# A change to a kernel

A Trainium2 kernel in raw Bass. Each change is traced through the code before it is run; then its result is given, and at the end why.

## The inputs

From the reference program:

~~~python
D_MODEL = 1024
BATCH = 1
SEQ = 256
DEPTH = 2
CHUNK = 64
N_MIXERS = 2
LRU_WIDTH = D_MODEL
LRU_BLOCKS = 8
LRU_BLOCK = LRU_WIDTH // LRU_BLOCKS
CONV_WIDTH = 4
LRU_C = 8.0
FOX_HEADS = 16
FOX_HEAD_DIM = D_MODEL // FOX_HEADS
Q_BLOCK = 2 * CHUNK
D_FF = 7 * D_MODEL // 2
N_EXPERTS = 8
TOP_K = 2
RMS_EPS = 1e-6
N_LRU = (DEPTH + 1) // 2
N_FOX = DEPTH // 2
N_DENSE = (DEPTH + 1) // 2
N_MOE = DEPTH // 2
kernel_name = "hybrid_rglru_fox_moe_trunk"
_drawn_inputs = setup_inputs
def setup_inputs(seed: int = 0) -> dict:
    key = jax.random.key(seed)
    ks = jax.random.split(key, 24)
    f32 = jnp.float32
    nrm = lambda k, shape, s: jax.random.normal(k, shape, f32) * s
    D = D_MODEL
    u = jax.random.uniform(ks[8], (N_LRU, LRU_WIDTH), f32, minval=0.9, maxval=0.999)
    a0 = u ** (1.0 / LRU_C)
    log_lambda = jnp.log(a0) - jnp.log1p(-a0)
    return {
        "x": nrm(ks[0], (BATCH, SEQ, D), 1.0),
        "norm_mix": 1.0 + nrm(ks[1], (DEPTH, D), 0.01),
        "norm_ffn": 1.0 + nrm(ks[2], (DEPTH, D), 0.01),
        "lru_w_in": nrm(ks[3], (N_LRU, D, 2 * LRU_WIDTH), D ** -0.5),
        "lru_conv_w": nrm(ks[4], (N_LRU, CONV_WIDTH, LRU_WIDTH), CONV_WIDTH ** -0.5),
        "lru_conv_b": nrm(ks[5], (N_LRU, LRU_WIDTH), 0.01),
        "lru_w_a": nrm(ks[6], (N_LRU, LRU_BLOCKS, LRU_BLOCK, LRU_BLOCK), LRU_BLOCK ** -0.5),
        "lru_b_a": nrm(ks[7], (N_LRU, LRU_WIDTH), 0.01),
        "lru_w_x": nrm(ks[9], (N_LRU, LRU_BLOCKS, LRU_BLOCK, LRU_BLOCK), LRU_BLOCK ** -0.5),
        "lru_b_x": nrm(ks[10], (N_LRU, LRU_WIDTH), 0.01),
        "lru_log_lambda": log_lambda,
        "lru_w_out": nrm(ks[11], (N_LRU, LRU_WIDTH, D), LRU_WIDTH ** -0.5),
        "fox_w_in": nrm(ks[12], (N_FOX, D, 4 * D + FOX_HEADS), D ** -0.5),
        "fox_b_f": jax.random.uniform(ks[13], (N_FOX, FOX_HEADS), f32, minval=1.0, maxval=6.0),
        "fox_q_gain": 1.0 + nrm(ks[14], (N_FOX, FOX_HEAD_DIM), 0.01),
        "fox_k_gain": 1.0 + nrm(ks[15], (N_FOX, FOX_HEAD_DIM), 0.01),
        "fox_w_out": nrm(ks[16], (N_FOX, D, D), D ** -0.5),
        "ffn_w_gate": nrm(ks[17], (N_DENSE, D, D_FF), D ** -0.5),
        "ffn_w_up": nrm(ks[18], (N_DENSE, D, D_FF), D ** -0.5),
        "ffn_w_down": nrm(ks[19], (N_DENSE, D_FF, D), D_FF ** -0.5),
        "moe_router": nrm(ks[20], (N_MOE, D, N_EXPERTS), D ** -0.5),
        "moe_w_gate": nrm(ks[21], (N_MOE, N_EXPERTS, D, D_FF), D ** -0.5),
        "moe_w_up": nrm(ks[22], (N_MOE, N_EXPERTS, D, D_FF), D ** -0.5),
        "moe_w_down": nrm(ks[23], (N_MOE, N_EXPERTS, D_FF, D), D_FF ** -0.5),
    }
def setup_inputs(seed=0):
    import zlib
    import numpy as np
    out = dict(_drawn_inputs(seed))
    spreads = {}
    factors = {'lru_b_a': 8.0, 'lru_b_x': 4.031, 'fox_q_gain': 4.012, 'fox_k_gain': 4.042}
    for name, (base, spread) in spreads.items():
        noise = np.random.default_rng([zlib.crc32(name.encode()), seed]).standard_normal(out[name].shape)
        drawn = base * np.exp(spread * noise) if base else spread * noise
        out[name] = __import__('jax').numpy.asarray(drawn.astype(out[name].dtype))
    for name, factor in factors.items():
        out[name] = (out[name] * factor).astype(out[name].dtype)
    return out
~~~

## The kernel

This version passes the check below. Parts that the changes do not touch are left out, as marked.

~~~python
from contextlib import ExitStack
import concourse.bass as bass
from concourse import mybir
P = 128
D = 1024
KT = D // P
T = 256
TT = T // P
F = 3584
CW = 512
UK = 4
FC = F // CW
H = 16
HD = D // H
E = 8
# ... lines 16 to 23 left out
FFN_UNITS = FC * 6
# ... lines 25 to 29 left out
PAIR_UNITS = 2 * FFN_UNITS
# ... lines 31 to 39 left out
AX_X = mybir.AxisListType.X
def base(c):
    return 0 if c == 0 else 4 + 6 * (c - 1)
def down(c):
    return base(c + 1) + 4 if c < FC - 1 else FFN_UNITS - 2
# ... lines 45 to 62 stand in the diff
        steps = range(PAIR_U[p])
        stage("G", p, steps)
        if p:
            stage("D", p - 1, range(0, 2))
# ... lines 67 to 73 stand in the diff
HEAVY = [i for i, unit in enumerate(TABLE) if unit[0] == 0]
def at(count, per, i):
    return count if i is None else i * per + count
# ... lines 77 to 82 left out
class Group:
    def __init__(self, i, ahead=0):
        self.i, self.ahead, self.m0 = i, ahead, N_MOE + ahead * PAIR_UNITS
    def units(self, n):
        return at(self.m0 + n, PAIR_UNITS, self.i)
    def nth(self, n, per=1):
        return at(per * self.ahead + n, per, self.i)
    def twice(self, n):
        return at(2 * self.ahead + n, 2, self.i)
    def col(self, later=0):
        return at(2 * (self.ahead + later), 2, self.i)
    def unit(self, kind, job, p, n):
        return PLACE[kind, job, p, n % PAIR_U[p]]
    def landed(self, i):
        per = PER_SLOT[slot(i)]
        return at(16 * (LANDED[i] + self.ahead * per), 16 * per, self.i)
    def split(self, n):
# ... lines 100 to 106 stand in the diff
NC = 2 * E
def hybrid_trunk(nc, x, norm_mix, norm_ffn, lru_w_in, lru_conv_w, lru_conv_b, lru_w_a, lru_b_a, lru_w_x, lru_b_x,
                 lru_log_lambda, lru_w_out, fox_w_in, fox_b_f, fox_q_gain, fox_k_gain, fox_w_out, ffn_w_gate,
                 ffn_w_up, ffn_w_down, moe_router, moe_w_gate, moe_w_up, moe_w_down, out):
    with ExitStack() as ctx:
        def sem(name):
            return ctx.enter_context(nc.semaphore(name))
        def sb(name, shape, dt=F32, where=None):
            return (where or ctx).enter_context(nc.sbuf_tensor(name, shape, dt))
        ps = ctx.enter_context(nc.psum_tensor("ps", [P, 8, CW], F32))
# ... lines 117 to 122 left out
        whi = sb("whi", [P, HR, UK * CW], F32R)
        X = sb("X", [P, TT, D])
        with ExitStack() as r3:
# ... lines 126 to 131 stand in the diff
        junk = rows3[:, TT * D:]
        hT_hi = sb("hT_hi", [P, KT, T], F32R)
        hT_lo = sb("hT_lo", [P, KT, T], F32R)
        ident = sb("ident", [P, P])
        ident_r = sb("ident_r", [P, P], F32R)
        upper = sb("upper", [P, P])
        ones = sb("ones", [P, P])
        mask = sb("mask", [P, T])
        mask_r = sb("mask_r", [P, T], F32R)
# ... lines 141 to 149 left out
        rstd = sb("rstd", [P, 8])
        mhalf = sb("mhalf", [P, H])
        PAR_CONVW, PAR_CONVB, PAR_BA, PAR_BX, PAR_LAM, PAR_MIX, PAR_FFN = 0, 32, 40, 48, 56, 64, 80
        GAIN = [PAR_MIX, PAR_FFN, PAR_MIX + KT, PAR_FFN + KT]
# ... lines 154 to 165 left out
        ids = sb("ids", [P, NC + 1], I32)
# ... lines 167 to 183 left out
        with ExitStack() as a3:
# ... lines 185 to 187 left out
            kT = sb("kT", [P, KT, T], where=a3)
            sg = [sb(s, [P, TT, CW], where=a3) for s in ("sg_a", "sg_b")]
# ... lines 190 to 197 stand in the diff
            sb("aT_home", [P, 4 * D], where=a4)
            hn_hi = sb("hn_hi", [P, TT, D], F32R, where=a4)
            hn_lo = sb("hn_lo", [P, TT, D], F32R, where=a4)
            with ExitStack() as g4:
                gb = sb("gb", [P, D], where=g4)
            gt = sb("gt", [P, 2 * CW], where=a4)
            gl = sb("gl", [P, CW], where=a4)
            S = sb("S", [P, TT, 2 * P], F32R, where=a4)
            ST = sb("ST", [P, 2, T], F32R, where=a4)
            tk = sb("tk", [P, 12, TT, E], where=a4)
# ... lines 208 to 211 left out
            vals = sb("vals", [P, 6, E], where=a4)
# ... lines 213 to 215 left out
            cols = sb("cols", [P, 2 * TT, 2], where=a4)
            weight = sb("weight", [P, 2], where=a4)
# ... lines 218 to 220 left out
        xg_hi, xg_lo = (h[:, 0:D].rearrange("p (k s) -> p k s", s=P) for h in (hTf_hi, hTf_lo))
        y_hi = (hTf_hi[:, D:2 * D], yl_hi[:])
        y_lo = (hTf_lo[:, D:2 * D], yl_lo[:])
# ... lines 224 to 234 left out
        lo_done = sem("lo_done")
        used = sem("used")
        x_in, par_in, wax_in, small_in, gb_in = (sem(s) for s in ("x_in", "par_in", "wax_in", "small_in", "gb_in"))
        consts, pow_done, gx_done = sem("consts"), sem("pow_done"), sem("gx_done")
        par_T, xn_T, gate_r, gate_i, f_mm, f_cum, f_T, qk_T, scored, probs_T, pv_done, o_T, routed, slotted = (
# ... lines 240 to 244 left out
        f_silu, f_ahi, squared, f_exp, fT_hi_done, qk_done, v_done, g_sig, exped, pT_done, o_hi, w_exp, hn_hi_done = (
            sem(s) for s in ("f_silu", "f_ahi", "squared", "f_exp", "fT_hi_done", "qk_done", "v_done", "g_sig",
                             "exped", "pT_done", "o_hi", "w_exp", "hn_hi_done"))
        chain, par_done, ms_done, xn_done, h_lo, conv_done, lam_neg, lam_done, small_lo, m2_done, z_done, z_lo = (
            sem(s) for s in ("chain", "par_done", "ms_done", "xn_done", "h_lo", "conv_done", "lam_neg", "lam_done",
                             "small_lo", "m2_done", "z_done", "z_lo"))
        x_done, f_act, f_alo, f_neg, f_log, f_negF, fT_lo_done, ssq_done, qn_done, nmax = (
            sem(s) for s in ("x_done", "f_act", "f_alo", "f_neg", "f_log", "f_negF", "fT_lo_done", "ssq_done",
                             "qn_done", "nmax"))
        o_done, o_lo, hn_done, hn_lo_done, picked, w_diff, listed, counted, edges, qkg_done, const_r = (
            sem(s) for s in ("o_done", "o_lo", "hn_done", "hn_lo_done", "picked", "w_diff", "listed", "counted",
                             "edges", "qkg_done", "const_r"))
        m_T, m_TS, m_gat = (sem(s) for s in ("m_T", "m_TS", "m_gat"))
        m_scat = [sem(f"m_scat{j}") for j in range(2)]
        m_yhi, m_silu, m_thi, m_ST, m_xh = (sem(s) for s in ("m_yhi", "m_silu", "m_thi", "m_ST", "m_xh"))
        m_ylo, m_acc, m_act, m_tlo, m_S, m_xl, m_col, m_fin = (
            sem(s) for s in ("m_ylo", "m_acc", "m_act", "m_tlo", "m_S", "m_xl", "m_col", "m_fin"))
# ... lines 262 to 268 stand in the diff
        def swiglu_units(gate, up, dn):
            def d(c):
# ... lines 271 to 302 left out
        def _(sp):
            for t in range(TT):
                sp.dma_start(X[:, t], x[0, t * P:(t + 1) * P, :]).then_inc(x_in, 16)
            for load in par_loads[4:]:
                sp.dma_start(*load).then_inc(par_in2, 16)
            for n, (w, rows, col) in enumerate(front_units()):
                if n == RR:
                    sp.wait_ge(used, 1)
                elif n > RR:
                    sp.wait_ge(lo_done, n - RR)
                sp.dma_start(raw[:, n % RR].rearrange("p (k n) -> p k n", k=UK), unit_of(w, rows, col)
                             ).then_inc(landed[n % RR], 16)
                if n == 4:
# ... lines 316 to 324 stand in the diff
                                                       "o (k p) n -> p (o k) n", p=P)
                    if group is OPENING and i == 0:
                        sp.wait_ge(lo_done, N_MOE - 1)
                        sp.wait_ge(used, N_MOE)
                    if group is not OPENING or last_in_slot(i) >= 0:
                        sp.wait_ge(used, group.units(last_in_slot(i) + 1))
                    sp.dma_start(ring[:, slot(i)].rearrange("p (k n) -> p k n", k=tiles), src
                                 ).then_inc(arrived[slot(i)], 16)
            sp.wait_ge(listed, 1)
            pair_loads(OPENING)
            pair_loads(SECOND)
            sp.wait_ge(counted, 1)
# ... lines 337 to 389 left out
        def _(act):
# ... lines 391 to 416 left out
            def transposed_hi(r, ks=range(KT)):
                for k in ks:
                    act.wait_ge(xn_T, 4 * r + k // 2 + 1)
                    nc.scalar.activation(hT_hi[:, k], ps[:, T_BANK0[r] + k // 2, (k % 2) * T:(k % 2 + 1) * T], ACT.Copy,
                                         scale=par[:, GAIN[r] + k:GAIN[r] + k + 1]).then_inc(h_hi, 1)
# ... lines 422 to 513 left out
            for cc in range(5):
# ... lines 515 to 528 left out
                if 1 <= cc <= 4:
# ... lines 530 to 533 left out
                    nc.scalar.activation(dst.rearrange("p c t -> p (c t)"),
                                         ps[:, 2 * q:2 * q + 2].rearrange("p b n -> p (b n)"), ACT.Copy,
                                         scale=qkg[:, q // 2:q // 2 + 1]).then_inc(qk_done, 1)
                if cc == 4:
                    for t in range(TT):
                        nc.scalar.activation(V[:, t, 0:CW], ps[:, bank + t], ACT.Copy,
                                             scale=rstd[:, 4 + t:5 + t]).then_inc(v_done, 1)
# ... lines 541 to 609 left out
            outputs_T_hi(2, 3)
            transposed_hi(3, LEFT)
# ... lines 612 to 631 stand in the diff
                nc.scalar.activation(y_hi[job], both(0) if job == 0 else ps[:, 2], ACT.Copy,
                                     scale=weight[:, job:job + 1]).then_inc(m_yhi, 1)
            def silu(group, p):
                act.wait_ge(used, group.units(group.unit("G", 0, p, -1) + 1))
                nc.scalar.activation(gt[:, 0:PAIR_W[p]], both(4, PAIR_W[p]), ACT.Silu).then_inc(m_silu, 1)
            def act_T_hi(group, p):
                bank = T_BANK[p > 0]
                act.wait_ge(m_T, group.nth(p + 1, PAIRS))
                nc.scalar.activation(aT_hi[:, p % 2].rearrange("p a s -> p (a s)")[:, 0:PAIR_W[p]],
                                     both(bank, PAIR_W[p]), ACT.Copy).then_inc(m_thi, 1)
            def light_silu(group, p):
                n = PAIR_W[p] // 2
                act.wait_ge(used, group.units(group.unit("G", 1, p, -1) + 1))
                nc.scalar.activation(gl[:, 0:n], ps[:, 6, 0:n], ACT.Silu).then_inc(l_silu, 1)
            def light_T_copy(group, p):
                act.wait_ge(l_T, group.nth(p + 1, PAIRS))
                nc.scalar.activation(light_T(p), light_T_bank(p), ACT.Copy).then_inc(l_copied, 1)
            def selection_T(group):
                act.wait_ge(m_TS, group.nth(1))
                if group is not OPENING:
                    act.wait_ge(m_scat[1], group.nth(0))
                nc.scalar.activation(ST[:].rearrange("p j t -> p (j t)"), ps[:, 0], ACT.Copy)
                nc.scalar.activation(weight[:], ps[:, 1, 0:6:3], ACT.Copy).then_inc(m_ST, 1)
            def gathered(group, following):
                gathered_hi(following)
                hi_to(PAIR_UNITS - 1, group)
                nxt[0] = 0
                hi_to(HEAVY[0], following)
                gathered_lo(following)
# ... lines 661 to 671 stand in the diff
                        act_T_hi(group, 0)
                        hi_to(unit("G", 0, 1, 0) + 3, group)
                        light_T_copy(group, 0)
                    hi_to(unit("G", 1, p, -1) + 3, group)
# ... lines 676 to 698 left out
            pair(OPENING, SECOND)
            pair(SECOND, Group(0, 2))
            act.wait_ge(counted, 1)
            loops = act.value_load(nblk_i[0:1, 0:1], min_val=LOOPS, max_val=LOOPS_MAX)
            with act.Fori(0, loops) as n:
# ... lines 704 to 714 stand in the diff
            def tokens_unit(m, b, src, k0, tiles, dst, first, last, steps=range(UK), between=None):
                pe.wait_ge(lo_done, at(m, FFN_UNITS, b))
                for k in steps:
                    for t in range(tiles):
                        hi, lo = src(k0 + k, t)
# ... lines 720 to 724 left out
                    if k == UK - 1:
                        ins.then_inc(used, 1)
# ... lines 727 to 736 left out
            def weights_unit(m, bank, half, columns=range(4)):
                pe.wait_ge(lo_done, m)
                for c in columns:
                    dst = ps[:, bank + c // 2, (c % 2) * T:(c % 2 + 1) * T]
                    for k in range(UK):
                        kk = half * UK + k
                        wh, wl = (w[:, m % n, k * CW + c * P:k * CW + (c + 1) * P] for w, n in ((whi, HR), (wlo, LR)))
                        mm(dst, wh, hT_hi[:, kk], start=half == 0 and k == 0 and c % 2 == 0, stop=False,
                           skip_group_check=True)
                        mm(dst, wh, hT_lo[:, kk], start=False, stop=False, skip_group_check=True)
                        ins = mm(dst, wl, hT_hi[:, kk], start=False, stop=half == 1 and k == UK - 1,
                                 skip_group_check=True)
# ... lines 749 to 929 left out
            def values(*rounds):
                for r in rounds:
# ... lines 932 to 934 left out
                    for a in range(4):
# ... lines 936 to 940 left out
                        ins = mm(dst, pT[:, r % 2, a], V[:, kt, vs], start=r % 3 == 0 and a == 0, stop=kt == qt,
                                 skip_group_check=True)
# ... lines 943 to 1027 left out
            def keep_busy(count):
                for n in range(count):
                    mm(ps[:, 4 + n % 2], ident_r[:], hT_hi[:, 0:2].rearrange("p k t -> p (k t)"), start=True,
                       stop=True)
            def router(ks):
                for k in ks:
                    pe.wait_ge(h_lo, 24 + k + 1)
                    for t in range(TT):
                        hi, lo = of_hT(k, t)
                        for n, a in enumerate((hi, lo)):
                            ins = mm(ps[:, 7, t * 2 * E:(t + 1) * 2 * E], a, rw2[:, k],
                                     start=t == 0 and k == 0 and n == 0, stop=k == KT - 1 and n == 1,
                                     skip_group_check=True)
# ... lines 1041 to 1045 left out
            stream_transposes(3, 1)
            keep_busy(3)
            router(RIGHT).then_inc(routed, 1)
# ... lines 1049 to 1079 stand in the diff
                for job in range(2):
                    for t in range(TT):
                        mm(ps[:, 0, job * T + t * P:job * T + (t + 1) * P], S[:, t, job * P:(job + 1) * P],
                           ident_r[:], start=job == 0 and t == 0, stop=True, skip_group_check=True)
# ... lines 1084 to 1090 left out
            def act_transposes(group, p):
                bank = T_BANK[p > 0]
                pe.wait_ge(m_act, group.nth(p + 1, PAIRS))
# ... lines 1094 to 1097 left out
            def light_transposes(group, p):
                pe.wait_ge(l_act, group.nth(p + 1, PAIRS))
                for a in range(PAIR_W[p] // P // 2):
                    ins = nc.tensor.transpose(ps[:, 3, a * P:(a + 1) * P], paired_rows(gl, a), ident[:])
# ... lines 1102 to 1119 stand in the diff
                pe.wait_ge(lo_done, group.split(HEAVY.index(i)))
                for k in range(tiles):
                    hi, lo = src(k)
                    for h in range(width // CW):
                        cols = slice(k * width + h * CW, k * width + (h + 1) * CW)
# ... lines 1125 to 1127 left out
                ins.then_inc(used, 1)
            def light_unit(group, i, src, bank, first, last):
                tiles, width = UK * CW // TABLE[i][4], TABLE[i][4]
                half = width // 2
                pe.wait_ge(arrived[slot(i)], group.landed(i))
                for k in range(tiles):
                    for g in range(2):
                        cols = slice(k * width + g * half, k * width + (g + 1) * half)
                        ins = mm(ps[g * HD:(g + 1) * HD, bank, 0:half], src(k), ring[:, slot(i), cols],
                                 start=first and k == 0, stop=last and k == tiles - 1, skip_group_check=True)
                ins.then_inc(used, 1)
# ... lines 1139 to 1146 left out
            def down_unit(group, job, p, n):
                i = group.unit("D", job, p, n)
                edge = (p == 0 and n == 0, p == PAIRS - 1 and n == PAIR_U[p] - 1)
                if job == 0:
                    heavy_unit(group, i, lambda k: (aT_hi[:, p % 2, 2 * n + k], aT_lo[:, p % 2, 2 * n + k]), 0, *edge)
                else:
# ... lines 1153 to 1164 stand in the diff
                            pe.wait_ge(m_ST, group.nth(1))
                            act_transposes(group, 0)
                        half_unit(group, "G", job, p, n)
                        if p == 1 and n == 0 and job == 0:
                            if group is not OPENING:
                                pe.wait_ge(m_acc, group.twice(2))
                            light_transposes(group, 0)
                    if p == 0:
                        if group is not OPENING:
                            pe.wait_ge(m_ylo, group.twice(0))
                            pe.wait_ge(m_ST, group.nth(0))
                            scatter(0)
                    else:
                        for job, n in turns(range(0, 2)):
                            if n == 0:
                                pe.wait_ge((m_tlo, l_copied)[job], group.nth(p, PAIRS))
                            down_unit(group, job, p - 1, n)
                    for job, n in turns(range(PAIR_U[p])):
                        if p and n == 0 and job == 1:
                            pe.wait_ge(l_act, group.nth(p, PAIRS))
                        if n == 0 and job == 0:
                            pe.wait_ge(m_silu, group.nth(p + 1, PAIRS))
                        half_unit(group, "U", job, p, n)
                        if p == 0 and n == 1 and job == 0:
                            pe.wait_ge(*((m_col, 1) if group is OPENING else (m_acc, group.twice(1))))
# ... lines 1190 to 1199 left out
                                act_transposes(group, p)
                pe.wait_ge(l_copied, group.nth(PAIRS, PAIRS))
# ... lines 1202 to 1222 stand in the diff
            loops = pe.value_load(nblk_i[0:1, 0:1], min_val=LOOPS, max_val=LOOPS_MAX)
            with pe.Fori(0, loops) as n:
                pair(Group(n, 2), Group(n, 3))
# ... lines 1226 to 1237 stand in the diff
            links = [0]
            def mark(ins):
# ... lines 1240 to 1243 left out
            def link(ins):
                mark(ins)
                settle()
            nxt = [1]
            def lo_to(n, group=None):
                if group is None:
                    while nxt[0] <= min(n, N_MOE - 1):
                        m = nxt[0]
                        dve.wait_ge(hi_done, m)
                        if m >= LR:
                            dve.wait_ge(used, m - LR + 1)
                        nc.vector.tensor_tensor(wlo[:, m % LR], raw[:, m % RR], whi[:, m % HR].bitcast(F32),
                                                ALU.subtract).then_inc(lo_done, 1)
                        nxt[0] += 1
                    return
                while nxt[0] < FFN_UNITS and HEAVY[nxt[0]] <= n:
                    q, i = nxt[0], HEAVY[nxt[0]]
                    dve.wait_ge(hi_done, group.split(q))
                    nc.vector.tensor_tensor(lows[:, slot(i)], ring[:, slot(i)],
                                            whi[:, 1 + q % SPLIT].bitcast(F32), ALU.subtract).then_inc(lo_done, 1)
                    nxt[0] += 1
# ... lines 1265 to 1326 left out
            for ch in range(2):
                lo_to(2 * ch + 3)
                cs = range(4 * ch, 4 * ch + 4)
                for w in range(CONV):
                    for c in cs:
                        src = xpad[:, c, w:w + T]
                        scale = par[:, PAR_CONVW + 8 * w + c:PAR_CONVW + 8 * w + c + 1]
# ... lines 1334 to 1502 left out
            def outputs_T_lo(*rounds):
                for r in rounds:
                    dve.wait_ge(o_hi, r + 1)
                    nc.vector.tensor_tensor(oT_lo[:, 2 * r:2 * r + 2].rearrange("p k t -> p (k t)"), ps[:, O_BANKS[r]],
                                            oT_hi[:, 2 * r:2 * r + 2].rearrange("p k t -> p (k t)").bitcast(F32),
                                            ALU.subtract).then_inc(o_lo, 1)
# ... lines 1509 to 1521 left out
            lo_to(N_FOXOUT)
            outputs_T_lo(0, 1)
            lo_to(N_FOXOUT + 1)
            outputs(2)
# ... lines 1526 to 1534 stand in the diff
            rank = tk[:, 1]
            for t in range(TT):
                ins = nc.vector.tensor_scalar(rank[:, t], iota[:, 0:E], -1.0, float(E + 1), ALU.mult, ALU.add)
            link(ins)
            link(nc.vector.tensor_tensor(order[:], iota[:, 0:E].unsqueeze(2).to_broadcast([P, E, E]),
# ... lines 1540 to 1558 left out
            link(nc.vector.tensor_reduce(tk[:, 2].rearrange("p t e -> p (t e)"),
                                         above.rearrange("p t e f -> p (t e) f"), AX_X, ALU.add))
            nc.vector.tensor_scalar(tk[:, 9], tk[:, 2], 1.5, None, ALU.is_lt).then_inc(picked, 1)
            nc.vector.tensor_scalar(tk[:, 3], tk[:, 2], 0.0, None, ALU.is_equal)
# ... lines 1563 to 1572 stand in the diff
                                             order[:].unsqueeze(1).to_broadcast([P, n, E, E]), ALU.mult))
                link(nc.vector.tensor_reduce(ranked[:, rows].rearrange("p v r -> p (v r)"),
                                             prod[:, rows].rearrange("p v r e -> p (v r) e"), AX_X, ALU.add))
            def in_pairs(a):
# ... lines 1577 to 1591 stand in the diff
            settle()
            link(nc.vector.tensor_tensor(order[:], srt[:, 1].unsqueeze(1).to_broadcast([P, E, E]),
# ... lines 1594 to 1616 stand in the diff
                link(nc.vector.reciprocal(tv[:, 5], tv[:, 4]))
                link(nc.vector.tensor_tensor(tv[:, 6], tv[:, 3], tv[:, 5], ALU.mult))
                nc.vector.tensor_tensor(tk[:, 7], tk[:, 3], bc(tv[:, 5]), ALU.mult)
                link(nc.vector.tensor_tensor(tk[:, 8], tk[:, 6], bc(tv[:, 6]), ALU.mult))
                link(nc.vector.tensor_tensor(vals[:, 2:4], tk[:, 7], tk[:, 8], ALU.add))
                by_rank(slice(2, 4))
                nc.vector.tensor_copy(cols[:, TT:2 * TT], ranked[:, 2:4, 0:E:BOTH]).then_inc(m_col, 1)
            def expert_lists():
                for v in range(4):
                    nc.vector.tensor_copy(in_pairs(tab[:, v, 0:E]), by_size(ranked[:, v]))
                for v in range(2, 4):
                    nc.vector.tensor_copy(in_pairs(tab[:, v, E:NC]), by_size(ranked[:, v])).then_inc(m_acc, 1)
                nc.vector.tensor_scalar(tab[:, 0:2, E:NC:2], ranked[:, 0:2, 0:BOTH], -float(P), None, ALU.add)
                nc.vector.tensor_scalar(tab[:, 0:2, E + 1:NC:2], ranked[:, 0:2, BOTH:E], -float(HD), None, ALU.add)
                nc.vector.tensor_copy(in_pairs(ids[:, E:NC]), by_size(ranked[:, 4]))
                nc.vector.tensor_scalar(srt[:, 0], vals[:, 5], float(P) + 0.5, None, ALU.is_gt)
                link(nc.vector.tensor_scalar(srt[:, 1], vals[:, 5], float(HD) + 0.5, None, ALU.is_gt))
                link(nc.vector.tensor_reduce(cnt, srt[:], AX_X, ALU.add))
                link(nc.vector.tensor_scalar(cnt[:, 1:2], cnt[:, 1:2], -float(BOTH), None, ALU.add))
                link(nc.vector.tensor_tensor(cnt[:, 0:1], cnt[:, 0:1], cnt[:, 1:2], ALU.max))
                nc.vector.tensor_scalar(nblk_i[:], cnt[:, 0:1], float(LOOPS), None, ALU.add).then_inc(counted, 1)
# ... lines 1638 to 1648 left out
            def y_to_lo(job, count):
                dve.wait_ge(m_yhi, count)
                nc.vector.scalar_tensor_tensor(out=y_lo[job], in0=both(0) if job == 0 else ps[:, 2],
                                               scalar=weight[:, job:job + 1], in1=y_hi[job].bitcast(F32),
                                               op0=ALU.mult, op1=ALU.subtract).then_inc(m_ylo, 1)
            def accumulate(j, group):
                dve.wait_ge(m_scat[j], group.nth(0))
                xj = X[:, :, j * CW:(j + 1) * CW]
                nc.vector.tensor_tensor(xj, ps[:, 2 * j:2 * j + 2], xj, ALU.add).then_inc(m_acc, 1)
            def product(group, p):
                n, bank = PAIR_W[p], 4
                dve.wait_ge(used, group.units(group.unit("U", 0, p, -1) + 1))
                dve.wait_ge(m_silu, group.nth(p + 1, PAIRS))
                nc.vector.tensor_tensor(gt[:, 0:n], gt[:, 0:n], both(bank, n), ALU.mult).then_inc(m_act, 1)
            def act_T_lo(group, p):
                n, bank = PAIR_W[p], T_BANK[p > 0]
                dve.wait_ge(m_thi, group.nth(p + 1, PAIRS))
                nc.vector.tensor_tensor(aT_lo[:, p % 2].rearrange("p a s -> p (a s)")[:, 0:n], both(bank, n),
                                        aT_hi[:, p % 2].rearrange("p a s -> p (a s)")[:, 0:n].bitcast(F32),
                                        ALU.subtract).then_inc(m_tlo, 1)
            def light_product(group, p):
                n = PAIR_W[p] // 2
                dve.wait_ge(used, group.units(group.unit("U", 1, p, -1) + 1))
# ... lines 1672 to 1679 stand in the diff
                nxt[0] = 0
                lo_to(HEAVY[0], following)
                light_rows(following)
# ... lines 1683 to 1698 stand in the diff
                        if group is not OPENING:
                            dve.wait_ge(m_acc, group.twice(0))
                            accumulate(0, group)
                        if following is not None:
# ... lines 1703 to 1713 left out
                    else:
# ... lines 1715 to 1718 left out
                        lo_to(unit("D", 1, p - 1, 3) + 2, group)
                        act_T_lo(group, p)
                if following is None:
                    lo_to(PAIR_UNITS - 1, group)
# ... lines 1723 to 1728 stand in the diff
            pair(SECOND, Group(0, 2))
            dve.wait_ge(counted, 1)
            loops = dve.value_load(nblk_i[0:1, 0:1], min_val=LOOPS, max_val=LOOPS_MAX)
            with dve.Fori(0, loops) as n:
# ... lines 1733 to 1745 stand in the diff
                    xj = X[:, t, j * CW:(j + 1) * CW]
                    nc.vector.tensor_tensor(xj, ps[:, 4 + 2 * j + t], xj, ALU.add).then_inc(m_fin, 1)
# ... lines 1748 to 1768 left out
~~~

## The check

Each version is built for the chip and then run in the instruction-level simulator with its race detector on. The run must end, and the outputs must be finite and agree with the reference within bounds. A version can fail by a data race, a semaphore race, a deadlock, NaN or inf, wrong values, a read of memory that it has not written, or a refusal by the build. The simulator fills memory that was never written with NaN and refuses most reads of bytes that still belong to an earlier tile. The race detector takes semaphore waits and drains, with what follows from them, as order. Queue order serves between TensorE's matmuls and transposes, except in the row-tile case below; on another engine it does not order a compute instruction's write after an earlier compute instruction's read, whatever the distance. It also counts as data races, when nothing orders them, two engines on one PSUM bank and 32-partition quadrant, reads included; two matmuls from different row tiles of one tiling mode into one bank and quadrant; and two Pool instructions in which different Q7 cores both read or both write the same 16 partitions, the cores being counted from each operand's start partition. A wait on an engine's compute instruction covers its earlier compute instructions. Most reads of SBUF or PSUM bytes last written under another tensor's name are refused, padding included.

## Change 1, to the kernel above

~~~diff
--- before.py
+++ after.py
@@ -45,18 +45,18 @@
 PAIRS = 4
 PAIR_W = [2 * CW, 2 * CW, 2 * CW, CW]
 PAIR_U = [w // CW * 2 for w in PAIR_W]
-def turns(steps):
+def turns(steps, jobs=(1, 0)):
     for b in range(0, len(steps), RUN):
-        for job in (1, 0):
+        for job in jobs:
             for n in steps[b:b + RUN]:
                 yield job, n
 def pair_table():
     units, place = [], {}
-    def stage(kind, p, steps):
+    def stage(kind, p, steps, jobs=(1, 0)):
         width = D if kind == "D" else PAIR_W[p]
         tiles = UK * CW // width
         row, col = (p * 2 * UK, 0) if kind == "D" else (0, p * 2 * CW)
-        for job, n in turns(steps):
+        for job, n in turns(steps, jobs):
             place[kind, job, p, n] = len(units)
             units.append((job, "GUD".index(kind), row + n * tiles, col, width))
     for p in range(PAIRS):
@@ -67,7 +67,7 @@
         stage("U", p, steps)
         if p:
             stage("D", p - 1, range(2, PAIR_U[p - 1]))
-    stage("D", PAIRS - 1, range(PAIR_U[PAIRS - 1]))
+    stage("D", PAIRS - 1, range(PAIR_U[PAIRS - 1]), (0, 1))
     assert len(units) == PAIR_UNITS == len(place)
     return units, place
 TABLE, PLACE = pair_table()
@@ -100,7 +100,7 @@
         return at(N_MOE + self.ahead * FFN_UNITS + n, FFN_UNITS, self.i)
 def freed(q):
     return HEAVY[q - SPLIT] + 1 - (PAIR_UNITS if q < SPLIT else 0)
-LIGHT_DONE = PLACE["D", 1, PAIRS - 1, PAIR_U[PAIRS - 1] - 1] + 1
+HEAVY_DONE = PLACE["D", 0, PAIRS - 1, PAIR_U[PAIRS - 1] - 1] + 1
 OPENING, SECOND = Group(0), Group(0, 1)
 BOTH = E // 2
 LOOPS, LOOPS_MAX = BOTH - 3, E - 3
@@ -126,6 +126,7 @@
             rows3 = sb("rows3", [P, 3 * D], where=r3)
         with ExitStack() as l3:
             yl_hi, yl_lo = (sb(s, [P, CW], F32R, where=l3) for s in ("yl_hi", "yl_lo"))
+            sb("yl_gap", [P, D], where=l3)
             xl = sb("xl", [P, KT, HD], where=l3)
         sb("rows3_home", [P, 3 * D])
         xn = rows3[:, 0:TT * D].rearrange("p (t d) -> p t d", t=TT)
@@ -190,8 +191,6 @@
             V = sb("V", [P, TT, D], where=a3)
             pT = sb("pT", [P, 2, 4, P], where=a3)
         with ExitStack() as a4:
-            with ExitStack() as h4:
-                hn = sb("hn", [P, TT, D], where=h4)
             with ExitStack() as t4:
                 aT_hi = sb("aT_hi", [P, 2, 2 * UK, P], F32R, where=t4)
                 aT_lo = sb("aT_lo", [P, 2, 2 * UK, P], F32R, where=t4)
@@ -262,7 +261,6 @@
         m_xs, l_silu, l_act, l_T, l_copied = (sem(s) for s in ("m_xs", "l_silu", "l_act", "l_T", "l_copied"))
         arrived = [sem(f"arrived{i}") for i in range(RING)]
         out_done, sumsq_v, par_in2, ff_T = sem("out_done"), sem("sumsq_v"), sem("par_in2"), sem("ff_T")
-        left_done = sem("left_done")
         h_f_done, xn_act = sem("h_f_done"), sem("xn_act")
         def unit_of(w, rows, col):
             return w[rows * P:(rows + UK) * P, col * CW:(col + 1) * CW].rearrange("(k p) n -> p k n", p=P)
@@ -316,9 +314,11 @@
                     sp.dma_start(wax[:, 0], lru_w_a[0].rearrange("h i j -> i h j")).then_inc(wax_in, 16)
                     sp.dma_start(wax[:, 1], lru_w_x[0].rearrange("h i j -> i h j")).then_inc(wax_in, 16)
             def pair_loads(group):
-                experts = tuple(sp.value_load(ids[0:1, bass.ds(group.col() + job, 1)], min_val=0, max_val=E - 1)
-                                for job in range(2))
+                experts = [None, None]
                 for i, (job, matrix, row, col, width) in enumerate(TABLE):
+                    if experts[job] is None:
+                        experts[job] = sp.value_load(ids[0:1, bass.ds(group.col() + job, 1)], min_val=0,
+                                                     max_val=E - 1)
                     tiles = UK * CW // width
                     src = expert_w[matrix][bass.ds(experts[job], 1), row * P:(row + tiles) * P, col:col + width
                                            ].rearrange("o (p k) n -> p (o k) n" if width == D and matrix == 2 else
@@ -612,20 +612,22 @@
             stream_squares(3, 0)
             transposed_hi(3, RIGHT)
             stream_squares(3, 1)
+            act.wait_ge(pow_done, 12)
+            act.wait_ge(hn_done, 2)
             for t in range(TT):
-                act.wait_ge(hn_done, t + 1)
-                nc.scalar.activation(hn_hi[:, t], hn[:, t], ACT.Copy).then_inc(hn_hi_done, 1)
+                nc.scalar.activation(hn_hi[:, t], xn[:, t], ACT.Copy, scale=rstd[:, 6 + t:7 + t]
+                                     ).then_inc(hn_hi_done, 1)
             def both(bank, n=2 * CW):
                 return ps[:, bank:bank + 2].rearrange("p b n -> p (b n)")[:, 0:n]
-            def pair_view():
-                return ps[:, 4:8].rearrange("p b n -> p (b n)").rearrange("p (k c) -> p k c", c=2 * P)
+            def pair_view(bank=4):
+                return ps[:, bank:bank + 4].rearrange("p b n -> p (b n)").rearrange("p (k c) -> p k c", c=2 * P)
             def gathered_hi(group):
                 act.wait_ge(m_gat, group.nth(1, 2))
                 nc.scalar.activation(xg_hi[:], pair_view()[:, :, 0:P], ACT.Copy)
                 nc.scalar.activation(xl[:], pair_view()[:, :, P:P + HD], ACT.Copy).then_inc(m_xh, 1)
             def gathered_lo(group):
-                act.wait_ge(m_gat, group.nth(2, 2))
-                nc.scalar.activation(xg_lo[:], pair_view()[:, :, 0:P], ACT.Copy).then_inc(m_xl, 1)
+                act.wait_ge(*((m_xs, 1) if group is OPENING else (m_gat, group.nth(2, 2))))
+                nc.scalar.activation(xg_lo[:], pair_view(0 if group is OPENING else 4)[:, :, 0:P], ACT.Copy).then_inc(m_xl, 1)
             def y_to_hi(job, done, weighed):
                 act.wait_ge(used, done)
                 act.wait_ge(m_ST, weighed)
@@ -661,11 +663,12 @@
             def pair(group, following):
                 unit = group.unit
                 nxt[0] = 1
+                if group is not OPENING:
+                    y_to_hi(0, group.units(HEAVY_DONE - PAIR_UNITS), group.nth(0))
                 hi_to(4, group)
                 if group is not OPENING:
-                    y_to_hi(1, group.units(LIGHT_DONE - PAIR_UNITS), group.nth(0))
+                    y_to_hi(1, group.units(0), group.nth(0))
                     hi_to(5, group)
-                    y_to_hi(0, group.units(0), group.nth(0))
                 for p in range(PAIRS):
                     if p == 1:
                         hi_to(unit("G", 0, 1, 0) + 2, group)
@@ -704,11 +707,8 @@
                 pair(Group(n, 2), Group(n, 3))
             last = Group(loops, 2)
             pair(last, None)
-            y_to_hi(1, last.units(LIGHT_DONE), last.nth(1))
-            for h in range(2):
-                act.wait_ge(*((left_done, 1), (used, last.units(PAIR_UNITS)))[h])
-                nc.scalar.activation(y_hi[0][:, h * CW:(h + 1) * CW], ps[:, h], ACT.Copy, scale=weight[:, 0:1]
-                                     ).then_inc(m_yhi, 1)
+            y_to_hi(0, last.units(HEAVY_DONE), last.nth(1))
+            y_to_hi(1, last.units(PAIR_UNITS), last.nth(1))
         @block.tensor
         def _(pe):
             mm = nc.tensor.matmul
@@ -1049,31 +1049,33 @@
             keep_busy(8)
             pe.wait_ge(picked, 1)
             sel = tk[:, 9]
-            mm(ps[:, 7, 32:32 + E], upper[:], sel[:, 0], start=True, stop=True, skip_group_check=True)
-            mm(ps[:, 7, 40:40 + E], ones[:], sel[:, 0], start=False, stop=False, skip_group_check=True)
-            mm(ps[:, 7, 40:40 + E], upper[:], sel[:, 1], start=False, stop=True, skip_group_check=True)
-            mm(ps[:, 7, 64:64 + E], ones[:], sel[:, 0], start=False, stop=False, skip_group_check=True)
+            mm(ps[:, 7, 64:64 + E], ones[:], sel[:, 0], start=True, stop=False, skip_group_check=True)
             mm(ps[:, 7, 64:64 + E], ones[:], sel[:, 1], start=False, stop=True,
                skip_group_check=True).then_inc(slotted, 1)
-            keep_busy(21)
+            mm(ps[:, 6, 32:32 + E], upper[:], sel[:, 0], start=True, stop=True, skip_group_check=True)
+            mm(ps[:, 6, 40:40 + E], ones[:], sel[:, 0], start=False, stop=False, skip_group_check=True)
+            mm(ps[:, 6, 40:40 + E], upper[:], sel[:, 1], start=False, stop=True,
+               skip_group_check=True).then_inc(slotted, 1)
+            keep_busy(10)
             def gather(group, part):
                 pe.wait_ge(m_S, group.nth(1))
                 h = (hn_hi, hn_lo)[part]
+                bank = 0 if group is OPENING and part else 4
                 for k in range(KT):
                     for t in range(TT):
-                        ins = mm(ps[:, 4 + k // 2, k % 2 * T:(k % 2 + 1) * T], h[:, t, k * P:(k + 1) * P], S[:, t],
+                        ins = mm(ps[:, bank + k // 2, k % 2 * T:(k % 2 + 1) * T], h[:, t, k * P:(k + 1) * P], S[:, t],
                                  start=k % 2 == 0 and t == 0, stop=t == 1, skip_group_check=True)
                 ins.then_inc(m_gat, 1)
             def scatter_one(bank, job, j, t):
                 rows = slice(j * HD, (j + 1) * HD) if job else slice(0, P)
                 cols = slice(0, CW) if job else slice(j * CW, (j + 1) * CW)
                 for q, y in enumerate((y_hi[job], y_lo[job])):
-                    ins = mm(ps[:, bank], ST[rows, job, t * P:(t + 1) * P], y[rows, cols], start=job == 1 and q == 0,
-                             stop=job == 0 and q == 1)
+                    ins = mm(ps[:, bank], ST[rows, job, t * P:(t + 1) * P], y[rows, cols], start=job == 0 and q == 0,
+                             stop=job == 1 and q == 1)
                 return ins
             def scatter(j):
                 for t in range(TT):
-                    for job in (1, 0):
+                    for job in range(2):
                         ins = scatter_one(2 * j + t, job, j, t)
                 ins.then_inc(m_scat[j], 1)
             def selection_transposes(group):
@@ -1102,18 +1104,6 @@
                 ins.then_inc(l_T, 1)
             def heavy_halves(i):
                 return whi[:, 1 + HEAVY.index(i) % SPLIT], lows[:, slot(i)]
-            def last_unit(group, p, n):
-                i = group.unit("D", 0, p, n)
-                w_hi, w_lo = heavy_halves(i)
-                pe.wait_ge(lo_done, group.split(HEAVY.index(i)))
-                for h in range(2):
-                    for k in range(UK // 2):
-                        hi, lo = aT_hi[:, p % 2, 2 * n + k], aT_lo[:, p % 2, 2 * n + k]
-                        cols = slice(k * D + h * CW, k * D + (h + 1) * CW)
-                        mm(ps[:, h], hi, w_hi[:, cols], start=False, stop=False)
-                        mm(ps[:, h], hi, w_lo[:, cols], start=False, stop=False)
-                        ins = mm(ps[:, h], lo, w_hi[:, cols], start=False, stop=k == UK // 2 - 1)
-                    ins.then_inc((left_done, used)[h], 1)
             def heavy_unit(group, i, src, bank, first, last):
                 tiles, width = UK * CW // TABLE[i][4], TABLE[i][4]
                 w_hi, w_lo = heavy_halves(i)
@@ -1153,12 +1143,13 @@
                     light_unit(group, i, lambda k: aTl[:, p % 2, 2 * n + k], 2, *edge)
             def pair(group, following):
                 pe.wait_ge(m_xh, group.nth(1))
-                pe.wait_ge(m_xl, group.nth(1))
                 pe.wait_ge(m_xs, group.nth(1))
                 for p in range(PAIRS):
                     for job, n in turns(range(PAIR_U[p])):
                         if p and n == 0 and job == 1:
                             pe.wait_ge(l_silu, group.nth(p, PAIRS))
+                        if p == 0 and n == 0 and job == 0:
+                            pe.wait_ge(m_xl, group.nth(1))
                         if p and n == 0 and job == 0:
                             pe.wait_ge(*((m_act, group.nth(1, PAIRS)) if p == 1 else (m_tlo, group.nth(p, PAIRS))))
                         if p == 1 and n == 0 and job == 0:
@@ -1202,21 +1193,18 @@
                 pe.wait_ge(m_tlo, group.nth(PAIRS, PAIRS))
                 if following is not None:
                     gather(following, 0)
-                for job, n in turns(range(2)):
-                    if job == 0 and n == 1 and following is None:
-                        last_unit(group, PAIRS - 1, 1)
-                    else:
-                        down_unit(group, job, PAIRS - 1, n)
+                for job, n in turns(range(2), (0, 1)):
+                    down_unit(group, job, PAIRS - 1, n)
                     if following is not None and job == 0 and n == 0:
                         pe.wait_ge(m_xh, following.nth(1))
                         gather(following, 1)
             pe.wait_ge(hn_hi_done, 2)
             gather(OPENING, 0)
             pe.wait_ge(hn_lo_done, 2)
+            gather(OPENING, 1)
             pe.wait_ge(m_xh, 1)
-            gather(OPENING, 1)
-            for n in range(12):
-                mm(ps[:, n % 2, 0:T], ident_r[:], mask_r[:], start=True, stop=True)
+            for n in range(6):
+                mm(ps[:, 4 + n % 2, 0:T], ident_r[:], mask_r[:], start=True, stop=True)
             pair(OPENING, SECOND)
             pair(SECOND, Group(0, 2))
             pe.wait_ge(counted, 1)
@@ -1226,12 +1214,12 @@
             last = Group(loops, 2)
             pair(last, None)
             pe.wait_ge(m_ST, last.nth(1))
-            for job in (1, 0):
+            for job in range(2):
+                pe.wait_ge(m_ylo, last.twice(1 + job))
                 for j in range(2):
-                    pe.wait_ge(m_ylo, last.twice(2 + j if job == 0 else 1))
                     for t in range(TT):
                         ins = scatter_one(4 + 2 * j + t, job, j, t)
-                        if job == 0:
+                        if job == 1:
                             ins.then_inc(m_scat[j], 1)
         @block.vector
         def _(dve):
@@ -1526,9 +1514,17 @@
             outputs(3)
             lo_to(N_FOXOUT + 3)
             outputs_T_lo(2, 3)
+            def gained(j):
+                cols = slice(j * CW, (j + 1) * CW)
+                if j == 0:
+                    dve.wait_ge(gb_in, 16)
+                dve.wait_ge(x_done, 5 + j)
+                nc.vector.tensor_tensor(xn[:, :, cols], X[:, :, cols], gb[:, cols].unsqueeze(1).to_broadcast([P, TT, CW]),
+                                        ALU.mult).then_inc(hn_done, 1)
             for j in range(2):
                 dve.wait_ge(used, N_FOXOUT + j + 3)
                 add_to_x(X_BANKS[j], j)
+                gained(j)
                 if j == 0:
                     transposed_lo(3, LEFT)
                     stream_mean_squares(3, 0)
@@ -1563,10 +1559,6 @@
             nc.vector.tensor_scalar(tk[:, 6], tk[:, 2], 1.0, None, ALU.is_equal)
             nc.vector.tensor_scalar(vals[:, 4], iota[:, 0:E], -1.0, None, ALU.add)
             dve.wait_ge(pow_done, 12)
-            dve.wait_ge(gb_in, 16)
-            def normed_rows(t):
-                nc.vector.scalar_tensor_tensor(out=hn[:, t], in0=X[:, t], scalar=rstd[:, 6 + t:7 + t], in1=gb[:],
-                                               op0=ALU.mult, op1=ALU.mult).then_inc(hn_done, 1)
             def by_rank(rows):
                 n = rows.stop - rows.start
                 link(nc.vector.tensor_tensor(prod[:, rows], vals[:, rows].unsqueeze(2).to_broadcast([P, n, E, E]),
@@ -1577,15 +1569,12 @@
                 return a.rearrange("p (n j) -> p j n", j=2)
             def by_size(a):
                 return a.rearrange("p (j n) -> p j n", j=2)
-            normed_rows(0)
             dve.wait_ge(slotted, 1)
             counts = ps[:, 7, 64:64 + E]
             link(nc.vector.scalar_tensor_tensor(out=srt[:, 0], in0=counts, scalar=float(E), in1=rank[:, 0],
                                                 op0=ALU.mult, op1=ALU.add))
             mark(nc.vector.tensor_tensor(order[:], srt[:, 0].unsqueeze(1).to_broadcast([P, E, E]),
                                          srt[:, 0].unsqueeze(2).to_broadcast([P, E, E]), ALU.is_ge))
-            nc.vector.tensor_tensor(vals[:, 0:2], ps[:, 7, 32:48].rearrange("p (t e) -> p t e", e=E), tk[:, 9],
-                                    ALU.mult)
             settle()
             mark(nc.vector.tensor_reduce(srt[:, 1], order[:], AX_X, ALU.add))
             nc.vector.tensor_copy(vals[:, 5], counts)
@@ -1594,23 +1583,26 @@
                                          iota[:, 0:E].unsqueeze(2).to_broadcast([P, E, E]), ALU.is_equal))
             by_rank(slice(4, 5))
             nc.vector.tensor_copy(in_pairs(ids[:, 0:E]), by_size(ranked[:, 4])).then_inc(listed, 1)
-            normed_rows(1)
+            dve.wait_ge(slotted, 2)
+            link(nc.vector.tensor_tensor(vals[:, 0:2], ps[:, 6, 32:48].rearrange("p (t e) -> p t e", e=E), tk[:, 9],
+                                         ALU.mult))
             by_rank(slice(0, 2))
             for job in range(2):
                 for t in range(TT):
                     ins = nc.vector.tensor_scalar(S[:, t, job * P:(job + 1) * P], (iota, iota2)[job][:],
                                                   ranked[:, t, job * BOTH:job * BOTH + 1], None, ALU.is_equal)
             ins.then_inc(m_S, 1)
+            for t in range(TT):
+                dve.wait_ge(hn_hi_done, t + 1)
+                nc.vector.scalar_tensor_tensor(out=hn_lo[:, t], in0=xn[:, t], scalar=rstd[:, 6 + t:7 + t],
+                                               in1=hn_hi[:, t].bitcast(F32), op0=ALU.mult, op1=ALU.subtract
+                                               ).then_inc(hn_lo_done, 1)
             link(nc.vector.scalar_tensor_tensor(out=tk[:, 4], in0=tk[:, 3], scalar=-BIG, in1=logits, op0=ALU.mult,
                                                 op1=ALU.add))
             nc.vector.tensor_reduce(tv[:, 0], logits, AX_X, ALU.max)
             link(nc.vector.tensor_reduce(tv[:, 1], tk[:, 4], AX_X, ALU.max))
             link(nc.vector.tensor_tensor(tv[:, 2], tv[:, 1], tv[:, 0], ALU.subtract))
             nc.vector.tensor_tensor(tv[:, 2], tv[:, 2], rstd[:, 6:8], ALU.mult).then_inc(w_diff, 1)
-            for t in range(TT):
-                dve.wait_ge(hn_hi_done, t + 1)
-                nc.vector.tensor_tensor(hn_lo[:, t], hn[:, t], hn_hi[:, t].bitcast(F32), ALU.subtract
-                                        ).then_inc(hn_lo_done, 1)
             def expert_weights():
                 dve.wait_ge(w_exp, 1)
                 link(nc.vector.tensor_scalar(tv[:, 4], tv[:, 3], 1.0, None, ALU.add))
@@ -1672,8 +1664,13 @@
                 dve.wait_ge(l_silu, group.nth(p + 1, PAIRS))
                 nc.vector.tensor_tensor(gl[:, 0:n], gl[:, 0:n], ps[:, 7, 0:n], ALU.mult).then_inc(l_act, 1)
             def light_rows(group):
-                dve.wait_ge(m_xl, group.nth(1))
-                nc.vector.tensor_tensor(xl[:], ps[:, 4:8].rearrange("p b n -> p (b n)").rearrange(
+                bank = 0 if group is OPENING else 4
+                if group is OPENING:
+                    dve.wait_ge(m_xh, 1)
+                    dve.wait_ge(m_gat, 2)
+                else:
+                    dve.wait_ge(m_xl, group.nth(1))
+                nc.vector.tensor_tensor(xl[:], ps[:, bank:bank + 4].rearrange("p b n -> p (b n)").rearrange(
                     "p (k c) -> p k c", c=2 * P)[:, :, P:P + HD], xl[:], ALU.add).then_inc(m_xs, 1)
             def finished(group, following):
                 lo_to(PAIR_UNITS - 1, group)
@@ -1683,16 +1680,11 @@
             def pair(group, following):
                 unit = group.unit
                 nxt[0] = 1
-                if group is OPENING:
-                    lo_to(2, group)
-                    expert_weights()
                 lo_to(4, group)
-                if group is OPENING:
-                    expert_lists()
-                else:
-                    y_to_lo(1, group.twice(-1))
+                if group is not OPENING:
+                    y_to_lo(0, group.twice(-1))
                     lo_to(5, group)
-                    y_to_lo(0, group.twice(0))
+                    y_to_lo(1, group.twice(0))
                 for p in range(PAIRS):
                     if p == 0:
                         lo_to(unit("G", 0, 0, -1) + 2, group)
@@ -1723,6 +1715,8 @@
                 else:
                     finished(group, following)
             light_rows(OPENING)
+            expert_weights()
+            expert_lists()
             nxt[0] = 0
             lo_to(HEAVY[0], OPENING)
             pair(OPENING, SECOND)
@@ -1733,13 +1727,8 @@
                 pair(Group(n, 2), Group(n, 3))
             last = Group(loops, 2)
             pair(last, None)
-            y_to_lo(1, last.twice(1))
-            for h in range(2):
-                half = slice(h * CW, (h + 1) * CW)
-                dve.wait_ge(m_yhi, last.twice(2 + h))
-                nc.vector.scalar_tensor_tensor(out=y_lo[0][:, half], in0=ps[:, h], scalar=weight[:, 0:1],
-                                               in1=y_hi[0][:, half].bitcast(F32), op0=ALU.mult, op1=ALU.subtract
-                                               ).then_inc(m_ylo, 1)
+            for job in range(2):
+                y_to_lo(job, last.twice(1 + job))
             for j in range(2):
                 for t in range(TT):
                     dve.wait_ge(m_scat[j], last.nth(1 + t))
~~~

### Trace

**1. The hunks, in order.**
- `turns`/`stage` take `jobs`; the last D stage runs heavy first; `HEAVY_DONE` replaces `LIGHT_DONE`.
- `yl_gap` [P, D] goes in before `xl`; `hn` and `left_done` go.
- `pair_loads` loads expert registers lazily.
- ACT: `hn_hi` comes from `xn` with scale `rstd`; the OPENING `gathered_lo` reads banks 0-3 on `m_xs`; `y_to_hi` order becomes 0, 1.
- PE: counts stay in bank 7, prefix sums move to bank 6, `slotted` counts to 2; the OPENING low gather writes banks 0-3; `scatter_one` starts on job 0; `last_unit` goes; the `m_xl` wait moves; warm-up matmuls move to banks 4-5; the tail runs jobs 0, 1.
- DVE: `gained(j)` writes `xn`; `normed_rows` goes; `hn_lo` comes from `xn`; `light_rows`, `expert_weights`, `expert_lists` and `y_to_lo` move.

**2. Unit numbers.** `FFN_UNITS` = 42, `PAIR_UNITS` = 84, `PAIR_U` = [4, 4, 4, 2]. The last D stage holds 4 units, 80 to 83. The line defining `RUN` is left out; the old order 1, 1, 0, 0 with `LIGHT_DONE` implies 2. New order: heavy 80, 81; light 82, 83. `HEAVY_DONE` = 82, and PE's `turns(range(2), (0, 1))` matches the table. `y_to_hi(0, group.units(-2), ...)` waits for the previous group's unit 81, `y_to_hi(1, group.units(0), ...)` for unit 83. The counts agree.

**3. Can the following group's gather hang?** PE runs `gather(following, 0)`, unit 80, `wait_ge(m_xh, following.nth(1))`, `gather(following, 1)`, unit 81. ACT's `gathered` runs `gathered_hi`, then `hi_to(83)`, the following group's first heavy split, then `gathered_lo`. Unit 80 needs `lo_done` at its split. The `hi_to` for it must precede or follow `gathered_hi`, which itself needs only `m_gat`, already raised. No cycle appears; the bodies of `hi_to` and `slot` are left out.

**4. `rows3` layout, in bytes per partition.** `rows3` is 12288 bytes. `xn` is 0-8191, `junk` is 8192-12287. `yl_hi` takes 0-2047, `yl_lo` 2048-4095, `yl_gap` 4096-8191, `xl` 8192-10239. So `xl` now overlays `junk`, not `xn`, and the total of 10240 fits under `rows3_home`. ACT writes `xl` after `m_gat` ≥ 1, while DVE may still read `xn[:, 1]` for `hn_lo`; the gap keeps the two apart. `yl_hi` is first written in SECOND's pair, long after `hn_lo_done` = 2. These overlaps close.

**5. Does `gained(j)` overwrite `xn` under a reader?** It waits `gb_in` 16 and `x_done` 5 + j, which orders its read of `X` behind `add_to_x` if that raises `x_done` once per call; that body is left out. The old `gb_in` wait stood just before `normed_rows`, which carried the `hn_done` increments, and both are restored. Earlier readers of `xn` are in the left-out lines; the `used` wait before `add_to_x` follows every earlier PE instruction. The author placed `xl` over `junk`, and `xn` is disjoint from it, so `stream_squares` does not clash. ACT reads `xn[:, t]` after `hn_done` 2 and `pow_done` 12, under the name `rows3`, written for both column halves. A per-partition `scale` on an SBUF input is legal.

**6. Removing `hn`.** The allocation was freed at once and sat under `aT_home` (16384 bytes), so addresses after it do not move. `gb` overlays `gt`; `gb` is now read earlier than before, and `gt` is written after the gather.

**7. Banks 6 and 7.** DVE reads `ps[:, 7, 64:72]` after `slotted` 1. The remaining slot matmuls write bank 6 and `keep_busy` writes banks 4-5, so there is no conflict on bank 7. `start=True` on `ps[:, 7, 64:72]` clears bits, not data, so the router logits at columns 0-31 survive. In bank 6 the first matmul clears the bank, columns 40-47 overwrite, then accumulate. Earlier readers of bank 6 on DVE precede the instruction that raises `picked`. ACT's `transposed_hi(3, RIGHT)` precedes `h_lo`, which `router` waits on. DVE reads bank 6 after `slotted` 2, before `m_S`.

**8. What follows `m_S` on DVE?** New order: the `S` writes with `m_S` 1, then the `hn_lo` loop, then
`scalar_tensor_tensor(out=tk[:, 4], in0=tk[:, 3], scalar=-BIG, in1=logits, ...)` and `tensor_reduce(tv[:, 0], logits, ...)`.
PE's `gather(OPENING, 0)` waits `hn_hi_done` 2 and `m_S` 1 and writes banks 4 to 7. If `logits` were in bank 7 this would clash. In the old code those reads also followed `m_S`, and `gather(OPENING, 0)` waited on `hn_hi_done` 2, which does not cover them. The router writes 2E columns per token tile (a high and a low weight half) that must be summed, and a VectorE instruction takes one PSUM input, so `logits` is most plausibly an SBUF sum. Its defining line is left out.

**9. OPENING low gather into banks 0-3.** PE: `wait hn_lo_done 2; gather(OPENING, 1)`. Earlier readers of banks 0-3 are `add_to_x` and the transposes' copies, which precede `hn_lo_done` on DVE and `hn_hi_done` on ACT. Meanwhile ACT reads banks 4-7 in `gathered_hi`: different banks. DVE's `light_rows` waits `m_xh` 1 (orders `xl`) and `m_gat` 2, reads banks 0-3, raises `m_xs` 1. ACT's `gathered_lo` waits `m_xs` 1, which follows `m_gat` 2, so the two readers of banks 0-3 are serialised. Warm-up matmuls on banks 4-5 follow `m_xh` 1.

**10. The moved `m_xl` wait.** For p = 0 the light G units run first and write bank 6 (`light_silu` reads `ps[:, 6]`) before `m_xl` is waited. For OPENING, ACT reads banks 0-3 then, and bank 6 was released by `m_xh` 1. For later groups `light_rows` waits `m_xl` before raising `m_xs`, and PE still waits `m_xs`, so bank 6 is free. Heavy units wait `m_xl` before reading `xg_lo`; the first OPENING write to bank 0 comes later still.

**11. `expert_weights` and `expert_lists` before `lo_to(HEAVY[0], OPENING)`.** `w_exp` comes from ACT after `w_diff`; its position among ACT's OPENING calls is left out. `w_diff` is raised before `light_rows`, which needs only `m_xh` and `m_gat`. A cycle needs ACT to wait before `w_exp`, directly or through PE's `used`, on a DVE increment that comes after `expert_weights`; the old code ran `lo_to(2)` first. Neighbours: `by_rank(slice(2, 4))` rewrites `prod` rows 2-3; `expert_lists` writes `srt` after earlier reads covered by `link` waits. `ids[:, E:NC]` is covered by `counted`. The lazy `value_load` of `ids` follows `listed` or `counted` as before.

**12. `y` order and scatter.** `m_yhi` and `m_ylo` count job 0 at `twice(-1)`, job 1 at `twice(0)`; PE waits `twice(0)` before `scatter(0)`. Each bank starts with job 0, q = 0, all 128 rows, then accumulates the 64-row job 1 matmuls. Are these different row tiles in one bank? Job 1 uses one row slice per j, and j selects the bank pair (2j + t), so each bank sees one 64-row tile. The 128-row matmuls are another tiling mode.

**13. The tail.** ACT reads banks 0-1 after unit 81 while PE writes bank 2 with units 82-83. PE waits `m_ylo` `twice(1)`, writes banks 4-7 with `start`, waits `twice(2)`, accumulates, and raises `m_scat[j]` twice, matching `last.nth(1 + t)`.

**14. Weighing.** No printed line shows a fault certain on every schedule. Possible faults, in order met: a leftover reader of `xn` or `logits` in unprinted lines, then a slot or wait mismatch from the reordered table. The riskiest new access is the pair of readers on banks 0-3, closed by `act.wait_ge(m_xs, 1)`. The forecast is a pass.

Verdict before the run: it passes the check (chance of passing: 62 in 100).

### Result

The version passed the check. It also gave the right result on a Trainium2 chip.

## Why change 1 passed

A near version failed with a data race:

~~~text
PsumBankConflict: PSUM bank conflict (core 0): DVE READ(ps) and the earlier Activation READ(ps) both use PSUM bank 0, partitions 0-31, and nothing orders them: the earlier instruction is Activation instruction #265 and engine DVE is only synchronized with Activation instructions through #264.
Prior Instruction I-2799 : ACT Activation wait:S[m_gat]>=2 out=[dt.float32r@hT_lo_set:[[2048, 128], [1, 1024]]] in=[dt.float32@ps_set:[[4096, 128], [256, 8], [1, 128]], 0, 1, 0] func=ActivationFunctionType.Copy  update:S[m_xl]++1
[cut]
~~~

From that version to this one:

~~~diff
--- before.py
+++ after.py
@@ -627,5 +627,5 @@
                 nc.scalar.activation(xl[:], pair_view()[:, :, P:P + HD], ACT.Copy).then_inc(m_xh, 1)
             def gathered_lo(group):
-                act.wait_ge(m_gat, group.nth(2, 2))
+                act.wait_ge(*((m_xs, 1) if group is OPENING else (m_gat, group.nth(2, 2))))
                 nc.scalar.activation(xg_lo[:], pair_view(0 if group is OPENING else 4)[:, :, 0:P], ACT.Copy).then_inc(m_xl, 1)
             def y_to_hi(job, done, weighed):
@@ -1144,5 +1144,4 @@
             def pair(group, following):
                 pe.wait_ge(m_xh, group.nth(1))
-                pe.wait_ge(m_xl, group.nth(1))
                 pe.wait_ge(m_xs, group.nth(1))
                 for p in range(PAIRS):
@@ -1150,4 +1149,6 @@
                         if p and n == 0 and job == 1:
                             pe.wait_ge(l_silu, group.nth(p, PAIRS))
+                        if p == 0 and n == 0 and job == 0:
+                            pe.wait_ge(m_xl, group.nth(1))
                         if p and n == 0 and job == 0:
                             pe.wait_ge(*((m_act, group.nth(1, PAIRS)) if p == 1 else (m_tlo, group.nth(p, PAIRS))))
@@ -1665,6 +1666,9 @@
             def light_rows(group):
                 bank = 0 if group is OPENING else 4
-                dve.wait_ge(m_xh, group.nth(1))
-                dve.wait_ge(m_gat, group.nth(2, 2))
+                if group is OPENING:
+                    dve.wait_ge(m_xh, 1)
+                    dve.wait_ge(m_gat, 2)
+                else:
+                    dve.wait_ge(m_xl, group.nth(1))
                 nc.vector.tensor_tensor(xl[:], ps[:, bank:bank + 4].rearrange("p b n -> p (b n)").rearrange(
                     "p (k c) -> p k c", c=2 * P)[:, :, P:P + HD], xl[:], ALU.add).then_inc(m_xs, 1)
~~~

The riskiest new accesses are the two readers of the OPENING low gather, which `bank = 0 if group is OPENING and part else 4` puts in banks 0-3: ScalarE's copy into `xg_lo` and VectorE's add in `light_rows`. They read different columns (`0:P` and `P:P + HD`) of the same banks on all partitions. The deciding rule is in the Trainium skill, "PSUM — Partial Sum Buffer": two engines on one bank and quadrant collide, read against read and disjoint columns included, and colliding readers mostly get wrong data. The check counts the same thing.

In the near version both readers waited on `m_gat` 2, and neither waited on the other. VectorE's `m_xh` wait covered ScalarE through #264, likely the `xl` copy, and not #265, which waits `S[m_gat]>=2` and raises `m_xl`. That is the bank 0 pair in the message.

Here `act.wait_ge(*((m_xs, 1) if group is OPENING ...` holds ScalarE until VectorE's read completes, and `m_xs` follows `dve.wait_ge(m_gat, 2)`, so the data is ready. Later groups use the reverse order on banks 4-7: `dve.wait_ge(m_xl, group.nth(1))`, the wait that protected this pair in the original kernel. PE's `m_xs` wait then also covers ScalarE's read before light units write bank 6. The version was also right on the chip.

The trace in hindsight. The forecast was right. Step 9 decided it, naming `m_xs` 1 as the line that serialises the two readers of banks 0-3; step 10 covered later groups through `m_xl`. The counts hold: 84 units, last stage 80 to 83, `xl` at bytes 8192-10239. Steps 2, 3, 5, 8 and 11 rested on left-out lines: `RUN` = 2 and `HEAVY_DONE` = 82 were inferred, the place of `logits` was a guess, and step 3 did not test for a cycle through `lo_done`. The run settles those doubts for these inputs, except the value of `RUN`, which no printed line fixes and which a pass does not show: no hang, no unordered reader of `xn` or `logits` was reported.

To carry over. When a change lets ScalarE and VectorE read one PSUM result off the same producer semaphore, check that one reader waits on the other's completion, for the opening group and for the loop groups separately. Disjoint columns of a bank do not separate them.
